# A change to a kernel

A Trainium2 kernel in Tile for eight cores. Each change is traced through the code before it is run; then its result is given, and at the end why.

## The inputs

From the reference program:

~~~python
D_MODEL = 1024
BATCH = 1
SEQ = 1024
DEPTH = 1
N_BRANCH = 3
A_WIDTH = D_MODEL
A_GROUPS = 4
A_CHUNK = 128
B_HEADS = 8
B_HEAD_DIM = 64
B_WIDTH = B_HEADS * B_HEAD_DIM
Q_BLOCK = 128
C_HEADS = 8
C_HEAD_DIM = 64
C_WIDTH = C_HEADS * C_HEAD_DIM
C_DECAY_LORA = 64
C_AAA_LORA = 64
C_MV_LORA = 32
C_GATE_LORA = 128
C_GN_EPS = 64e-5
D_FF = ((8 * D_MODEL // 3 + 255) // 256) * 256
A_COLS = 2 * A_WIDTH
B_COLS = 3 * B_WIDTH + B_HEADS
C_COLS = 3 * C_WIDTH + C_DECAY_LORA + C_AAA_LORA + C_GATE_LORA
G_COLS = N_BRANCH * D_MODEL
IN_COLS = A_COLS + B_COLS + C_COLS + G_COLS
IN_SPLITS = (A_COLS, A_COLS + B_COLS, A_COLS + B_COLS + C_COLS)
B_SPLITS = (B_WIDTH, 2 * B_WIDTH, 3 * B_WIDTH)
C_SPLITS = (C_WIDTH, 2 * C_WIDTH, 3 * C_WIDTH, 3 * C_WIDTH + C_DECAY_LORA,
            3 * C_WIDTH + C_DECAY_LORA + C_AAA_LORA)
NORM_EPS = 1e-6
LN_EPS = 1e-5
kernel_name = 'hybrid_gated_gmlp_fox_rwkv7'
_first_inputs = setup_float32
_narrow_inputs = setup_float32
~~~

The reference program's inputs, by name, type and shape, before any split over the cores:

~~~text
x: bfloat16 [1, 1024, 1024]
norm_mix: bfloat16 [1, 1024]
w_in: bfloat16 [1, 1024, 8456]
gate_bias: bfloat16 [1, 3, 1024]
a_ln_g: bfloat16 [1, 1024]
a_ln_b: bfloat16 [1, 1024]
a_w_s: bfloat16 [1, 4, 128, 128]
a_b_s: bfloat16 [1, 4, 128]
b_f_bias: bfloat16 [1, 8]
c_mu: bfloat16 [1, 1792]
c_w0: bfloat16 [1, 512]
c_w_up: bfloat16 [1, 64, 512]
c_a0: bfloat16 [1, 512]
c_a_up: bfloat16 [1, 64, 512]
c_g_up: bfloat16 [1, 128, 512]
c_k_k: bfloat16 [1, 512]
c_k_a: bfloat16 [1, 512]
c_r_k: bfloat16 [1, 8, 64]
c_lnx_g: bfloat16 [1, 512]
c_lnx_b: bfloat16 [1, 512]
c_v0: bfloat16 [0, 512]
c_v_down: bfloat16 [0, 512, 32]
c_v_up: bfloat16 [0, 32, 512]
p_a: bfloat16 [1, 1024, 1024]
p_b: bfloat16 [1, 512, 1024]
p_c: bfloat16 [1, 512, 1024]
w_out: bfloat16 [1, 1024, 1024]
norm_ffn: bfloat16 [1, 1024]
w_gate_up: bfloat16 [1, 1024, 5632]
w_down: bfloat16 [1, 2816, 1024]
norm_final: bfloat16 [1024]
~~~

## The kernel

This version passes the check below. Parts that the changes do not touch are left out, as marked.

~~~python
import contextlib
import numpy as np
import ml_dtypes
import concourse.bass as bass
from concourse import mybir
BF = mybir.dt.bfloat16
F32 = mybir.dt.float32
AF = mybir.ActivationFunctionType
ALU = mybir.AluOpType
AX = ("core_a", "core_b", "hbm")
GRP = [list(range(8))]
B0, C0, G0 = 2048, 3592, 5384
EM05 = 0.6065306597126334
def input_shard_spec():
    d1 = (None, AX)
    return {
        "c_w0": d1, "c_a0": d1, "c_k_k": d1, "c_k_a": d1, "c_lnx_g": d1, "c_lnx_b": d1,
        "c_r_k": (None, AX, None), "b_f_bias": d1,
        "c_w_up": (None, None, AX), "c_a_up": (None, None, AX), "c_g_up": (None, None, AX),
    }
def _tables():
    p = np.arange(128)
# ... lines 23 to 46 left out
def kernel(tc, ins, outs):
    nc = tc.nc
    V, S, G, T, DQ = nc.vector, nc.scalar, nc.gpsimd, nc.tensor, nc.sync
    tab, off = _tables()
    tabd = nc.inline_tensor(tab, name="ctab")
    NOSYNC = mybir.DependencyInfo(mybir.DependencyClass.NoSync, mybir.DependencyReason.DATA)
    SYNC = mybir.DependencyInfo(mybir.DependencyClass.Sync, mybir.DependencyReason.DATA)
    def act(out, in_, f, **kw):
        return S.activation(out, in_, f, **kw)
    def after(a, b):
        tc.add_manual_dep(a.ins, b.ins.name, NOSYNC, reason="table order")
    with contextlib.ExitStack() as es:
# ... lines 59 to 62 left out
        p1 = s1.enter_context(tc.sbuf_pool(name="p1", bufs=1))
# ... lines 64 to 66 left out
        def bank(dt=F32, tag="cr"):
            return ps.tile([128, 512 if dt == F32 else 1024], dt, tag=tag, name=tag, bufs={"cr": 3, "sb": 2, "fl": 1, "nt": 2}[tag])
        def fbank(dt=F32):
            return bank(dt, "fl")
        def nbank(dt=F32):
            return bank(dt, "nt")
        C = cp.tile([128, tab.shape[1]], BF, name="ctab_s")
        def cst(k):
            o, n = off[k]
            return C[:, o:o + n]
        def t1(n, w=512, dt=BF, tag=None, **kw):
            return p1.tile([128, w], dt, name=n, tag=tag or n, **kw)
        xo = cp.tile([128, 1024], BF, name="xo")
        rx_u = cp.tile([128, 8, 128], BF, name="rx_u")
        rx_v = cp.tile([128, 8, 128], BF, name="rx_v")
        rx_g = cp.tile([128, 8, 384], BF, name="rx_g")
        rx_yb = cp.tile([128, 8, 64], BF, name="rx_yb")
        rx_yc = cp.tile([64, 8, 128], BF, name="rx_yc")
        asT = cp.tile([128, 512], BF, name="asT")
        vec = cp.tile([128, 40], F32, name="vec")
        vom = cp.tile([128, 40], F32, name="vom")
        vhf = cp.tile([128, 40], F32, name="vhf")
        sc = cp.tile([128, 8], F32, name="sc")
        up = cp.tile([128, 8, 128], BF, name="up")
        vp = cp.tile([128, 8, 128], BF, name="vp")
        gp = cp.tile([128, 8, 384], BF, name="gp", tag="gp")
        payb = cp.tile([128, 8, 64], BF, name="payb")
        payc = cp.tile([64, 1024], BF, name="payc")
        xT = p0.tile([128, 8, 1024], BF, name="xT")
        Wlo = p0.tile([128, 8, 256], BF, name="Wlo")
        WF = p0.tile([128, 8, 1], BF, name="WF")
        W5 = p0.tile([128, 8, 320], BF, name="W5")
        WU = p0.tile([128, 8, 704], BF, name="WU")
        wup = p1.tile([128, 64], BF, name="wup")
        gupw = p1.tile([128, 64], BF, name="gupw")
        stg = p1.tile([40, 128], BF, name="stg")
        fbt = p1.tile([1, 1], BF, name="fbt")
        bsr = p1.tile([1, 512], BF, name="bsr")
        win = ins["w_in"][0].rearrange("(k p) n -> p k n", p=128)
        x = ins["x"][0]
        DQ.dma_start(out=C[:, 0:128], in_=tabd[:, 0:128])
        stga = p1.tile([10, 128], BF, name="stga")
        DQ.dma_start(out=stga[0:8, :], in_=ins["norm_mix"][0].rearrange("(k p) -> k p", p=128))
        DQ.dma_start(out=stga[8:10, :], in_=ins["c_mu"][0, 1536:1792].rearrange("(k p) -> k p", p=128))
        xtags = ["ar", "bmat", "kmat", "R1", "WZ"]
        xin = []
        for i in range(8):
            xin.append(p1.tile([128, 1024], BF, tag=xtags[i % 5], name="xin"))
        for i in range(4):
            DQ.dma_start(out=xin[i][:], in_=x[i * 128:(i + 1) * 128, :])
        DQ.dma_start(out=xo[:], in_=x[bass.ds(pid * 128, 128), :])
        for i in range(4, 8):
            DQ.dma_start(out=xin[i][:], in_=x[i * 128:(i + 1) * 128, :])
        DQ.dma_start(out=Wlo[:], in_=win[:, :, C0 + 1536:C0 + 1792])
        for j, o in enumerate((C0 + 512, C0, C0 + 1024, B0, B0 + 512)):
            DQ.dma_start(out=W5[:, :, j * 64:(j + 1) * 64], in_=win[:, :, bass.ds(pid * 64 + o, 64)])
            if j == 1:
                cmu3 = ins["c_mu"][0, 0:1536].rearrange("(r j) -> r j", r=3)[:, bass.ds(pid * 64, 64)]
                DQ.dma_start(out=stg[7:10, :].rearrange("o (a j) -> o a j", a=2), in_=cmu3[:, None, :].to_broadcast([3, 2, 64]))
                DQ.dma_start(out=stg[10:13, :], in_=ins["gate_bias"][0].rearrange("b (k p) -> (b k) p", p=128)[bass.ds(pid * 3, 3), :])
                DQ.dma_start(out=WF[:], in_=win[:, :, bass.ds(pid + (B0 + 1536), 1)])
                DQ.dma_start(out=wup[0:64, :], in_=ins["c_w_up"][0])
                DQ.dma_start(out=wup[64:128, :], in_=ins["c_a_up"][0])
        DQ.dma_start(out=C[:, 128:], in_=tabd[:, 128:])
        DQ.dma_start(out=gupw[:], in_=ins["c_g_up"][0])
        DQ.dma_start(out=WU[:, :, 512:640], in_=win[:, :, bass.ds(pid * 128 + 1024, 128)])
        DQ.dma_start(out=WU[:, :, 640:704], in_=win[:, :, bass.ds(pid * 64 + (B0 + 1024), 64)])
        DQ.dma_start(out=WU[:, :, 0:128], in_=win[:, :, bass.ds(pid * 128, 128)])
        DQ.dma_start(out=WU[:, :, 128:512], in_=win[:, :, bass.ds(pid * 384 + G0, 384)])
        DQ.dma_start_transpose(out=asT[:, None, :], in_=ins["a_w_s"][0].rearrange("g t s -> (g t) s"))
        idt = cst("ident")
        V.memset(sc[:, 0:1], 1024e-6)
        V.memset(sc[:, 1:2], 64e-5)
        V.memset(sc[:, 2:3], 0.5 * float(np.log(65536.0)))
        V.memset(sc[:, 3:4], -0.5)
        V.memset(sc[:, 4:5], 1.0)
        eps6, epsg, kkb, mhalf, one1 = (sc[:, i:i + 1] for i in range(5))
        def rpow(dst, src, eps):
            G.tensor_scalar(out=dst, in0=src, scalar1=eps, scalar2=None, op0=ALU.add)
            G.tensor_tensor(out=dst, in0=dst, in1=mhalf, op=ALU.pow)
        for j, k in enumerate(("c_k_k", "c_w0", "c_a0", "c_k_a", "c_lnx_g", "c_lnx_b")):
            G.dma_start(out=stg[j:1 + j, :].rearrange("o (a j) -> o a j", a=2), in_=ins[k][0:1, None, :].to_broadcast([1, 2, 64]))
        G.dma_start(out=stg[6:7, :].rearrange("o (a j) -> o a j", a=2), in_=ins["c_r_k"][0][0:1, None, :].to_broadcast([1, 2, 64]))
        G.dma_start(out=stg[13:21, :], in_=ins["norm_ffn"][0].rearrange("(k p) -> k p", p=128))
        G.dma_start(out=fbt[:], in_=ins["b_f_bias"][0:1, :])
        G.dma_start(out=bsr[:], in_=ins["a_b_s"][0].rearrange("g t -> (g t)")[None, :])
        gm = cp.tile([128, 8], F32, name="gm")
        vn_ = ["kk", "w0", "a0", "ka", "lxg", "lxb", "rk", "mur", "muk", "muv"]
        ix = {n: 10 + i for i, n in enumerate(vn_)}
        def vc(n, t=vec):
            return t[:, ix[n]:ix[n] + 1]
        gffn = vec[:, 23:31]
        def sl(h):
            return slice(64 * h, 64 * h + 64)
        def cs(g):
            return slice(64 * g, 64 * g + 64)
        def v3(t, b=64):
            return t[:].rearrange("p (a b) -> p a b", b=b)
        xoT = p0.tile([128, 8, 128], BF, name="xoT")
        ssx = cp.tile([128, 24], F32, name="ssx")
        xs = xin[0:4] + [xo] + xin[4:8]
        smask = t1("smask")
        G.memset(smask[:], 1.0)
        G.memset(v3(smask)[:, :, 0:1], 0.0)
        e3 = p1.tile([128, 8, 65], BF, name="e3")
        G.memset(e3[:, :, 0:1], 1.0)
        wm = p1.tile([128, 512], BF, name="wm", tag="vnat")
        V.memset(wm[:], 0.0)
        xh = {}
        def sq_a(i):
            j = p1.tile([128, 1024], BF, tag="prT", name="sqa", bufs=2)
            act(j[:], xs[i][:], AF.Square, accum_out=ssx[:, i:i + 1])
        def sq_v(i):
            j = p1.tile([128, 1024], BF, tag="pr", name="sqv", bufs=2)
            V.scalar_tensor_tensor(out=j[:], in0=xs[i][:], scalar=1.0, in1=xs[i][:], op0=ALU.mult, op1=ALU.mult, accum_out=ssx[:, i:i + 1])
        def rstd(a, b):
            act(ssx[:, 9 + a:9 + b], ssx[:, a:b], AF.Ln, bias=eps6)
            act(ssx[:, 9 + a:9 + b], ssx[:, 9 + a:9 + b], AF.Exp, scale=-0.5)
        def scale(i, e=None):
            xh[i] = p1.tile([128, 1024], BF, tag="F%d" % (i % 4 + 1), name="xh")
            (e or V).tensor_scalar(out=xh[i][:], in0=xs[i][:], scalar1=ssx[:, 9 + i:10 + i], scalar2=None, op0=ALU.mult)
        pts = {}
        def trans(i, h, c):
            if h not in pts:
                pts[h] = [bank(BF, "sb"), bank(BF, "sb"), nbank(BF), nbank(BF)] if h == 0 else [bank(BF), bank(BF), bank(BF), fbank(BF)]
            for k in range(8):
                o = (k % 2) * 512 + c * 128
                T.transpose(pts[h][k // 2][:, o:o + 128], xh[i][:, k * 128:(k + 1) * 128], idt)
        def evac(h, k, e):
            src = pts[h][k // 2][:, (k % 2) * 512:(k % 2) * 512 + 512]
            dst = xT[:, k, h * 512:h * 512 + 512]
            if e == "a":
                act(dst, src, AF.Copy, scale=gm[:, k:k + 1])
            else:
                V.tensor_scalar(out=dst, in0=src, scalar1=gm[:, k:k + 1], scalar2=None, op0=ALU.mult)
        def hs_mm(j):
            p = bank()
            for k in range(8):
                for h in range(2):
                    T.matmul(p[sl(h), :], W5[:, k, j * 64:(j + 1) * 64], xT[:, k, h * 512:h * 512 + 512], start=(k == 0), stop=(k == 7))
            return p
        def hs_a(t, p, mu):
            act(t[:], p[:], AF.Copy, scale=vc(mu, vom))
        def hs_v(t, p, mu):
            V.scalar_tensor_tensor(out=t[:, 1:512], in0=p[:, 0:511], scalar=vc(mu), in1=t[:, 1:512], op0=ALU.mult, op1=ALU.add)
            V.scalar_tensor_tensor(out=t[64:128, 0:1], in0=p[0:64, 511:512], scalar=vc(mu)[0:64, :], in1=t[64:128, 0:1], op0=ALU.mult, op1=ALU.add)
        kT, rT, vT = t1("kT"), t1("rT"), t1("vT")
        kks, kkr, kkT = t1("kks"), t1("kkr"), t1("kkT")
        knb = t1("knb", dt=F32, tag="F4")
        kn = t1("kn", dt=F32, tag="F1")
        ld = t1("ld", dt=F32, tag="F2")
        cc_ = t1("cc_", dt=F32, tag="F3")
        ath, e2 = t1("ath"), t1("e2")
        eL = p1.tile([128, 8], F32, name="eL")
        fn = p1.tile([128, 8], F32, name="fn")
        fw = p1.tile([128, 40], F32, name="fw")
        fx = p1.tile([128, 8], F32, name="fx")
        kfb = p1.tile([128, 1], F32, name="kfb")
        ar = p1.tile([128, 8, 128], BF, name="ar", tag="ar")
        bT, kaT, kp, kf, bpos = t1("bT"), t1("kaT"), t1("kp"), t1("kf"), t1("bpos")
        lop = p1.tile([128, 2, 129], BF, name="lop")
        lall = p1.tile([128, 8, 258], BF, name="lall", tag="lall")
        qa = p1.tile([128, 1024], BF, name="qa")
        ka = p1.tile([128, 1024], BF, name="ka")
# ... lines 231 to 233 left out
        mupf = p1.tile([128, 256], F32, name="mupf")
        G.memset(mupf[:, 128:256], 1.0)
        BL = [p1.tile([128, 8, 64], BF, name="BL%d" % l) for l in range(1, 6)]
        idh = cst("identh")
        HG = [(h, g) for g in range(8) for h in range(2)]
        bmat = p1.tile([128, 8, 128], BF, name="bmat", tag="bmat")
        kmat = p1.tile([128, 8, 128], BF, name="kmat", tag="kmat")
        R1 = p1.tile([128, 8, 128], BF, name="R1", tag="R1")
        nat = {n: p1.tile([128, 8, 64], BF, name="nat" + n) for n in ("b", "k", "v")}
        bulk = []
        def ld_bulk(out, in_):
            d = DQ.dma_start(out=out, in_=in_)
            prev = bulk[0] if len(bulk) < 4 else bulk[-3]
            tc.add_manual_dep(d.ins, prev.ins.name, SYNC, reason="few loads in flight")
            bulk.append(d)
        def a2a(dst, src):
            with tc.collective(replica_groups=GRP, shared_outs=[dst], sems=1) as cc:
                (recv,) = cc.sems
                cc.remote_dma_broadcast_einops(dst, src, remote_sem=recv, rearrange="R p S f -> S p R f")
                cc.wait_inc(recv, 16, acquire=[dst])
        def m4(n):
            return cst(n)[:, None, :].to_broadcast([128, 4, 128])
        def mh(n):
            return cst(n)[:, None, :].to_broadcast([128, 4, 64])
        def cA(s):
            return slice(256 * s, 256 * s + 256)
        def gA(s):
            return slice(4 * s, 4 * s + 4)
        ET = mybir.EngineType
        wgu = ins["w_gate_up"][0].rearrange("(k p) n -> p k n", p=128)
        gus = []
        def load_gu(j, pool, tag):
            t = pool.tile([128, 8, 2, 512], BF, name="gu", tag=tag)
            w = 512 if j < 5 else 256
            for s_ in range(2):
                for k in range(0, 8, 4):
                    ld_bulk(t[:, k:k + 4, s_, 0:w], wgu[:, k:k + 4, 2816 * s_ + j * 512:2816 * s_ + j * 512 + w])
            gus.append(t)
        es.enter_context(tc.manual_schedule(engines={ET.PE, ET.Activation, ET.DVE, ET.Pool}))
        S.preload_act_table_set("natural_log_exp_and_others")
        V.memset(fx[:, 0:1], 0.0)
        pwm = bank()
        for i in range(6):
            T.matmul(pwm[:], wm[:, 0:128], wm[:], start=True, stop=True)
        pva = bank(BF)
        T.transpose(pva[:, 0:10], stga[:, :], idt[0:10, 0:10])
        for i in range(8):
            T.matmul(pwm[:], wm[:, 0:128], wm[:], start=True, stop=True)
        V.tensor_copy(vec[:, 0:10], pva[:, 0:10])
        V.tensor_scalar(out=vom[:, 8:10], in0=vec[:, 8:10], scalar1=-1.0, scalar2=1.0, op0=ALU.mult, op1=ALU.add)
        V.tensor_scalar(out=gm[:], in0=vec[:, 0:8], scalar1=32.0, scalar2=None, op0=ALU.mult)
        sq_a(0)
        sq_a(1)
        sq_v(2)
        rstd(0, 2)
        scale(0)
        scale(1)
        trans(0, 0, 0)
        trans(1, 0, 1)
        sq_a(3)
        rstd(2, 4)
        scale(2)
        scale(3)
        trans(2, 0, 2)
        trans(3, 0, 3)
        sq_v(5)
        sq_a(4)
        sq_a(6)
        for k in (0, 1):
            evac(0, k, "v")
        rstd(4, 7)
        sq_v(7)
        scale(4, G)
        scale(5)
        scale(6)
        pt = bank(BF, "sb")
        for k in range(8):
            T.transpose(pt[:, k * 128:(k + 1) * 128], xh[4][:, k * 128:(k + 1) * 128], idt)
        sq_a(8)
        trans(5, 1, 0)
        trans(6, 1, 1)
        for k in (2, 3):
            evac(0, k, "v")
        rstd(7, 9)
        for k in range(4, 8):
            evac(0, k, "a")
        V.tensor_tensor(out=xoT[:], in0=pt[:].rearrange("p (a b) -> p a b", b=128), in1=gm[:, :, None].to_broadcast([128, 8, 128]), op=ALU.mult)
        scale(7)
        scale(8)
        pl_ = bank(F32, "sb")
        for i in range(2):
            for k in range(8):
                T.matmul(pl_[:, i * 128:(i + 1) * 128], Wlo[:, k, i * 128:(i + 1) * 128], xoT[:, k, :], start=(k == 0), stop=(k == 7))
        trans(7, 1, 2)
        trans(8, 1, 3)
        for i in range(2):
            mu, om = vec[:, 8 + i:9 + i], vom[:, 8 + i:9 + i]
            pi = pl_[:, i * 128:(i + 1) * 128]
            act(lop[:, i, 0:128], pi, AF.Copy, scale=om)
            act(lop[:, i, 128:129], pi[:, 127:128], AF.Copy, scale=mu)
            V.scalar_tensor_tensor(out=lop[:, i, 1:128], in0=pi[:, 0:127], scalar=mu, in1=lop[:, i, 1:128], op0=ALU.mult, op1=ALU.add)
        with tc.collective(replica_groups=GRP, shared_outs=[lall[:]], sems=1) as cc:
            (recv,) = cc.sems
# ... lines 337 to 339 left out
        def fmm(t):
            for k in range(8):
                T.matmul(pf[:, t:t + 1], xT[:, k, t * 128:(t + 1) * 128], WF[:, k, :], start=(k == 0), stop=False)
            T.matmul(pf[:, t:t + 1], cst("ones")[0:1, :], fbt[:], start=False, stop=True)
        pv = bank(BF, "sb")
        T.transpose(pv[:, 0:21], stg[0:21, :], idt[0:21, 0:21])
        for t in range(4):
            fmm(t)
        for k in range(8):
            evac(1, k, "a" if k % 2 else "v")
        V.tensor_copy(vec[:, 10:31], pv[:, 0:21])
        V.tensor_scalar(out=vom[:, 10:31], in0=vec[:, 10:31], scalar1=-1.0, scalar2=1.0, op0=ALU.mult, op1=ALU.add)
        V.tensor_scalar(out=vhf[:, 10:31], in0=vec[:, 10:31], scalar1=0.5, scalar2=None, op0=ALU.mult)
        V.tensor_scalar(out=kfb[:], in0=vc("ka", vhf), scalar1=-1.0, scalar2=1.0, op0=ALU.mult, op1=ALU.add)
        for t in range(4, 8):
            fmm(t)
        V.tensor_copy(fn[:], pf[:, 0:8])
        act(fw[:, 0:8], fn[:], AF.Abs)
        act(fw[:, 0:8], fw[:, 0:8], AF.Exp, scale=-1.0)
        act(fw[:, 0:8], fw[:, 0:8], AF.Ln, bias=one1)
        S.preload_act_table_set("exp_and_others")
        streams = []
        def fill(us):
            while us > 0 and streams:
                try:
                    us -= next(streams[0])
                except StopIteration:
                    streams.pop(0)
        def drain(g):
            while g in streams:
                fill(0.01)
        def gelu2(dst, p, n):
            sqt = p1.tile([128, 4, 128], BF, name="gsq", bufs=2)
            sq = sqt[:, 0:n, :]
            act(sq, p, AF.Square, scale=0.044715 ** 0.5)
            V.scalar_tensor_tensor(out=sq, in0=sq, scalar=1.0, in1=p, op0=ALU.add, op1=ALU.mult)
            tht = p1.tile([128, 4, 128], BF, name="gth", bufs=2)
            th = tht[:, 0:n, :]
            act(th, sq, AF.Tanh, scale=(2.0 / np.pi) ** 0.5)
            V.scalar_tensor_tensor(out=dst, in0=th, scalar=1.0, in1=p, op0=ALU.add, op1=ALU.mult)
        def natural():
            pend = []
            def step(e):
                if pend:
                    pend.pop()()
                pend.append(e)
            for h in range(2):
# ... lines 387 to 391 left out
                def ev(p=p, hs=hs):
                    act(qa[0:64, hs], p[0:64, :], AF.Copy, scale=0.125)
                    act(ka[0:64, hs], p[64:128, :], AF.Copy)
                step(ev)
            vnat = p1.tile([128, 8, 64], BF, name="vnat", tag="vnat")
# ... lines 397 to 405 left out
                def ev(q=q, pq=pq):
                    gelu2(vp[:, 2 * q:2 * q + 2, :], pq[:, :, 0:128], 2)
                    act(vnat[:, q * 2:q * 2 + 2, :], pq[:, :, 128:192], AF.Copy)
                    if q == 3:
                        a2a(rx_v[:], vp[:])
                step(ev)
            for b in range(4):
                for h in range(2):
# ... lines 414 to 418 left out
                    def ev(b=b, h=h, p=p):
                        if b == 0:
                            gelu2(up[:, 4 * h:4 * h + 4, :], v3(p, 128), 4)
                            if h == 1:
                                a2a(rx_u[:], up[:])
                        else:
                            act(gp[:, 4 * h:4 * h + 4, (b - 1) * 128:b * 128], v3(p, 128), AF.Tanh, scale=0.5, bias=vhf[:, 19 + b:20 + b])
                            if b == 3 and h == 1:
                                a2a(rx_g[:], gp[:])
                    step(ev)
            step(None)
            s0.close()
            gup.append(es.enter_context(tc.sbuf_pool(name="gup", bufs=2, side="right", reuse_waits="tile")))
            load_gu(0, gup[0], "gu")
            load_gu(1, gup[0], "gu")
        gup, box2 = [], []
        def attention():
            V.scalar_tensor_tensor(out=fw[:, 8:16], in0=fn[:], scalar=0.0, in1=fw[:, 0:8], op0=ALU.min, op1=ALU.subtract)
            V.tensor_tensor_scan(fx[:, 1:8], one1.to_broadcast([128, 7]), fw[:, 8:15], 0.0, op0=ALU.mult, op1=ALU.add)
            act(mupf[:, 0:128], cst("mup"), AF.Copy)
            pc_ = fbank()
            T.matmul(pc_[:, 0:8], mupf[:, 0:128], fw[:, 8:16], start=True, stop=False)
            T.matmul(pc_[:, 0:8], mupf[:, 128:256], fx[:], start=False, stop=True)
            yield 0.1
            c3n = p1.tile([128, 8, 4], BF, name="c3n")
            V.tensor_scalar(out=fw[:, 16:24], in0=pc_[:, 0:8], scalar1=-1.0, scalar2=None, op0=ALU.mult)
            for i in range(3):
                V.tensor_copy(c3n[:, :, i], fw[:, 16:24])
                if i < 2:
                    V.tensor_tensor(out=fw[:, 16:24], in0=fw[:, 16:24], in1=c3n[:, :, i], op=ALU.subtract)
            yield 0.3
            for h in range(2):
                p = nbank()
                for i in range(4):
                    T.matmul(p[64:67, i * 128:(i + 1) * 128], c3n[:, 4 * h + i, 0:3], idt, start=True, stop=True)
                yield 0.3
                act(ka[64:67, h * 512:h * 512 + 512], p[64:67, :], AF.Copy)
            sts, prs, prTs = {}, {}, {}
            vnat = box2[0]
            def scores(i):
                nk = (i + 1) * 128
                nb = (nk + 511) // 512
                st = p1.tile([128, 8], F32, name="st", bufs=4)
                sts[i] = st
                pbk = []
                for b in range(nb):
                    w = min(512, nk - b * 512)
                    p = bank(F32, "sb")
                    lastb = b == nb - 1
                    T.matmul(p[:, 0:w], qa[0:67, i * 128:(i + 1) * 128], ka[0:67, b * 512:b * 512 + w], start=True, stop=not lastb)
                    if lastb:
                        T.matmul(p[:, w - 128:w], idt, cst("mneg"), start=False, stop=True)
                    pbk.append((p, w))
                yield 0.264 * nb
                for b in range(nb):
                    p, w = pbk[b]
                    V.tensor_reduce(out=st[:, b:b + 1], in_=p[:, 0:w], axis=mybir.AxisListType.X, op=ALU.max, negate=True)
                if nb == 2:
                    V.tensor_tensor(out=st[:, 0:1], in0=st[:, 0:1], in1=st[:, 1:2], op=ALU.min)
                pr = p1.tile([128, 1024], BF, name="pr", bufs=2)
                prs[i] = pr
                for b in range(nb):
                    p, w = pbk[b]
                    act(pr[:, b * 512:b * 512 + w], p[:, 0:w], AF.Exp, bias=st[:, 0:1], accum_out=st[:, 3 + b:4 + b])
                if nb == 2:
                    V.tensor_tensor(out=st[:, 3:4], in0=st[:, 3:4], in1=st[:, 4:5], op=ALU.add)
                V.reciprocal(st[:, 5:6], st[:, 3:4])
            def probs(i):
                nk = (i + 1) * 128
                ptp = fbank(BF)
                pr = prs.pop(i)
                for b in range(i + 1):
                    T.transpose(ptp[:, b * 128:(b + 1) * 128], pr[:, b * 128:(b + 1) * 128], idt)
                    yield 0.066
                prT = p1.tile([128, 1024], BF, name="prT", bufs=2)
                prTs[i] = prT
                V.tensor_copy(prT[:, 0:nk], ptp[:, 0:nk])
            def outp(i):
                po = nbank()
                prT = prTs.pop(i)
                for b in range(i + 1):
                    T.matmul(po[:, 0:64], prT[:, b * 128:(b + 1) * 128], vnat[:, b, :], start=(b == 0), stop=(b == i))
                    yield 0.033
                act(payb[:, i, :], po[:, 0:64], AF.Copy, scale=sts.pop(i)[:, 5:6])
            for i in range(10):
                if i < 8:
# ... lines 505 to 509 left out
            a2a(rx_yb[:], payb[:])
        nst = natural()
        ast = attention()
        streams += [nst, ast]
        pk_ = hs_mm(0)
        hs_a(kT, pk_, "muk")
        fill(1.0)
        bulk.append(V.tensor_tensor(out=la4[:, 1:8, :, 0], in0=la4[:, 1:8, :, 0], in1=la4[:, 0:7, :, 128], op=ALU.add))
        pa_w = pl.tile([128, 8, 1024], BF, name="pa_w", tag="wa")
        pbc_w = pl.tile([128, 8, 1024], BF, name="pbc_w", tag="wbc")
        wo_w = pl.tile([128, 8, 1024], BF, name="wo_w", tag="wo")
# ... lines 521 to 523 left out
        lng = cp.tile([128, 1024], BF, name="lng")
        lnb = cp.tile([128, 1024], BF, name="lnb")
        nfin = cp.tile([128, 1024], BF, name="nfin")
        ld_bulk(lng[:], ins["a_ln_g"][0:1, :].to_broadcast([128, 1024]))
        ld_bulk(lnb[:], ins["a_ln_b"][0:1, :].to_broadcast([128, 1024]))
        ld_bulk(nfin[:], ins["norm_final"][None, :].to_broadcast([128, 1024]))
        l1v = lall[:].rearrange("p (h s q) c -> p h s q c", h=2, s=2)[:, :, :, :, 0:128]
        pa_, pw = fbank(), bank(F32, "sb")
        for h in range(2):
            T.matmul(pa_[sl(h), :], wup[64:128, :], l1[64:128, 4 * h:4 * h + 4, :], start=True, stop=True)
        for s in range(2):
            act(l1v[0:64, :, s], l1v[0:64, :, s], AF.Tanh)
            for h in range(2):
                T.matmul(pw[sl(h), cA(s)], wup[0:64, :], l1v[0:64, h, s], start=True, stop=True)
        hs_v(kT, pk_, "muk")
        V.tensor_scalar(out=kkr[:], in0=kT[:], scalar1=vc("kk"), scalar2=None, op0=ALU.mult)
        V.tensor_tensor(out=kks[:], in0=kkr[:], in1=kkr[:], op=ALU.mult)
        for s in range(2):
            act(ld[:, cA(s)], pw[:, cA(s)], AF.Tanh, scale=0.5, bias=vc("w0", vhf))
        act(ath[:], pa_[:], AF.Tanh, scale=0.5, bias=vc("a0", vhf))
        pk = bank()
        T.matmul(pk[:], cst("bones"), kks[:], start=True, stop=True)
        pr_ = hs_mm(1)
        act(kf[:], ath[:], AF.Identity, scale=vc("ka", vhf), bias=kfb[:])
        for s in range(2):
            V.tensor_scalar(out=ld[:, cA(s)], in0=ld[:, cA(s)], scalar1=-0.5 * EM05, scalar2=-0.5 * EM05, op0=ALU.mult, op1=ALU.add)
            V.tensor_tensor_scan(cc_[:, cA(s)], smask[:, cA(s)], ld[:, cA(s)], 0.0, op0=ALU.mult, op1=ALU.add)
            V.tensor_scalar(out=kn[:, cA(s)], in0=pk[:, cA(s)], scalar1=1e-24, scalar2=None, op0=ALU.max)
            G.tensor_tensor(out=knb[:, cA(s)], in0=kn[:, cA(s)], in1=mhalf.to_broadcast([128, 256]), op=ALU.pow)
            act(e2[:, cA(s)], cc_[:, cA(s)], AF.Exp, scale=-1.0)
            act(e3[:, gA(s), 1:65], v3(cc_)[:, gA(s)], AF.Exp)
        hs_a(rT, pr_, "mur")
        act(eL[:], v3(cc_)[:, :, 63], AF.Exp)
        G.tensor_tensor(out=kp[:], in0=kT[:], in1=kf[:], op=ALU.mult)
        pv_ = hs_mm(2)
        for s in range(2):
            V.tensor_tensor(out=kkT[:, cA(s)], in0=kkr[:, cA(s)], in1=knb[:, cA(s)], op=ALU.mult)
            V.scalar_tensor_tensor(out=bpos[:, cA(s)], in0=ath[:, cA(s)], scalar=1.0, in1=kkT[:, cA(s)], op0=ALU.add, op1=ALU.mult)
            V.tensor_tensor(out=bT[:, cA(s)], in0=bpos[:, cA(s)], in1=e2[:, cA(s)], op=ALU.mult)
            V.tensor_tensor(out=ar[:, gA(s), 0:64], in0=v3(kkT)[:, gA(s)], in1=e3[:, gA(s), 0:64], op=ALU.mult)
            if s == 0:
                hs_v(rT, pr_, "mur")
            V.tensor_tensor(out=ar[:, gA(s), 64:128], in0=v3(rT)[:, gA(s)], in1=e3[:, gA(s), 1:65], op=ALU.mult)
        hs_a(vT, pv_, "muv")
        fill(2.0)
        def chunkmm(lt, dst, mask, s):
            p = bank()
            for g in range(4):
                for h in range(2):
                    T.matmul(p[sl(h), g * 128:(g + 1) * 128], lt[sl(h), cs(s * 4 + g)], ar[sl(h), s * 4 + g, :], start=True, stop=True)
            V.tensor_tensor(out=dst[:, gA(s), :], in0=v3(p, 128), in1=m4(mask), op=ALU.mult)
        TT = p1.tile([128, 8, 64], BF, tag="TT", name="TT", bufs=2)
        Tm = p1.tile([128, 8, 64], BF, tag="Tm", name="Tm", bufs=2)
        for s in range(2):
            p = bank()
            for g in range(4):
                for h in range(2):
                    T.matmul(p[sl(h), cs(g)], ar[sl(h), s * 4 + g, 0:64], bT[sl(h), cs(s * 4 + g)], start=True, stop=True)
            chunkmm(bT, bmat, "mbcn", s)
            V.tensor_tensor(out=Tm[:, gA(s)], in0=v3(p)[:, 0:4], in1=mh("ml1"), op=ALU.mult)
            V.tensor_tensor(out=Tm[:, gA(s)], in0=Tm[:, gA(s)], in1=mh("identh"), op=ALU.add)
            V.tensor_tensor(out=TT[:, gA(s)], in0=bmat[:, gA(s), 0:64], in1=mh("mt0"), op=ALU.mult)
            V.tensor_tensor(out=TT[:, gA(s)], in0=TT[:, gA(s)], in1=mh("identh"), op=ALU.add)
            G.tensor_tensor(out=BL[0][:, gA(s)], in0=bmat[:, gA(s), 0:64], in1=mh("mt1"), op=ALU.mult)
            fill(0.5)
        for l in range(2, 6):
            G.tensor_tensor(out=BL[l - 1][:], in0=bmat[:, :, 0:64], in1=cst("mt%d" % l)[:, None, :].to_broadcast([128, 8, 64]), op=ALU.mult)
        box = []
        def rside():
            V.tensor_tensor(out=kaT[:], in0=kp[:], in1=e2[:], op=ALU.mult)
            hs_v(vT, pv_, "muv")
            for s_ in (1,):
                for (src, dst, sc_) in ((lambda h, g: ar[sl(h), g, 0:64], R1[:, :, 0:64], 1.0), (lambda h, g: bT[sl(h), cs(g)], nat["b"][:], -0.5)):
                    p = bank(BF, "sb")
                    for h, g in HG:
                        T.transpose(p[sl(h), cs(g)], src(h, g), idt[sl(h), sl(h)])
                    yield 0.27
                    act(dst, p[:, 0:512].rearrange("p (a b) -> p a b", b=64), AF.Copy, scale=sc_)
            vcT = t1("vcT", tag="vcT")
            pvc = bank(F32, "sb")
            T.matmul(pvc[:], cst("cen"), vT[:], start=True, stop=True)
            yield 0.27
            act(vcT[:], pvc[:], AF.Copy)
            for s in range(2):
                p = bank(F32, "sb")
                for g in range(4):
                    for h in range(2):
                        T.matmul(p[sl(h), g * 128:(g + 1) * 128], kaT[sl(h), cs(s * 4 + g)], ar[sl(h), s * 4 + g, :], start=True, stop=True)
                yield 0.3
                V.tensor_tensor(out=kmat[:, gA(s), :], in0=v3(p, 128), in1=m4("mbc"), op=ALU.mult)
# ... lines 614 to 645 left out
        def half_mm(dst, lf, rf, q, first):
            for g in range(4):
                for h in range(2):
                    gg = q * 4 + g
                    T.matmul(dst[sl(h), cs(g)], lf[sl(h), gg, :], rf[sl(h), gg, :], start=first, stop=first or g == 3)
        def evq(q, dst, src):
            if q == 0:
                V.tensor_copy(dst, src)
            else:
                act(dst, src, AF.Copy)
        def pq4(p):
            return p[:, 0:256].rearrange("p (a b) -> p a b", b=64)
        for l in range(5):
            X = p1.tile([128, 8, 64], BF, tag="X", name="X", bufs=2)
            TTn = p1.tile([128, 8, 64], BF, tag="TT", name="TT", bufs=2)
            Tn = p1.tile([128, 8, 64], BF, tag="Tm", name="Tm", bufs=2) if l < 4 else None
# ... lines 662 to 681 left out
        WZ = p1.tile([128, 8, 128], BF, name="WZ", tag="WZ")
        for gg in range(2):
            p = bank()
            for g in range(4):
                for h in range(2):
                    T.matmul(p[sl(h), g * 128:(g + 1) * 128], TT[sl(h), gg * 4 + g, :], R1[sl(h), gg * 4 + g, :], start=True, stop=True)
            evq(gg, WZ[:, gg * 4:gg * 4 + 4, :], v3(p, 128))
        fill(0.6)
        MT = p1.tile([128, 8, 64], BF, name="MT", tag="ath")
        QT = p1.tile([128, 8, 64], BF, name="QT", tag="kkT")
        Nx = p1.tile([128, 8, 128], F32, name="Nx", tag="lall")
        St = p1.tile([128, 8, 128], BF, name="St", tag="F1")
        Se = p1.tile([128, 64], BF, name="Se")
        G.memset(Nx[:, :, 64:128], 0.0)
        pM, pN, pQ = bank(), bank(), bank()
        for h in range(2):
            T.matmul(pM[sl(h), :], idt[sl(h), sl(h)], idh[sl(h), None, :].to_broadcast([64, 8, 64]), start=True, stop=False)
        for h, g in HG:
            T.matmul(pM[sl(h), cs(g)], WZ[sl(h), g, 0:64], nat["b"][sl(h), g, :], start=False, stop=(g == 7))
        act(MT[:], v3(pM), AF.Copy)
        for i, (h, g) in enumerate(HG):
            T.matmul(pN[sl(h), cs(g)], nat["k"][sl(h), g, :], nat["v"][sl(h), g, :], start=(i < 2), stop=False)
        for h, g in HG:
            T.matmul(pN[sl(h), cs(g)], nat["b"][sl(h), g, :], WZ[sl(h), g, 64:128], start=False, stop=(g == 7))
        V.tensor_tensor(out=Nx[:, :, 0:64], in0=v3(pN), in1=eL[:, :, None].to_broadcast([128, 8, 64]), op=ALU.mult)
        V.memset(St[:, 0, :], 0.0)
        V.tensor_copy(St[64:128, 0, 64:128], idh[64:128, :])
        for h in range(2):
            T.matmul(pQ[sl(h), :], idt[sl(h), sl(h)], ar[sl(h), :, 64:128], start=True, stop=False)
        for h, g in HG:
            T.matmul(pQ[sl(h), cs(g)], WZ[sl(h), g, 0:64], bmat[sl(h), g, 64:128], start=False, stop=(g == 7))
        act(QT[:], v3(pQ), AF.Copy)
        py, pz = bank(), bank(F32, "sb")
        for g in range(8):
            p = bank()
            for h in range(2):
                if g < 7 or h == 0:
                    T.matmul(p[sl(h), 0:128], MT[sl(h), g, :], St[sl(h), g, :], start=True, stop=True)
            if g < 7:
                V.scalar_tensor_tensor(out=St[:, g + 1, :], in0=p[:, 0:128], scalar=eL[:, g:g + 1], in1=Nx[:, g, :], op0=ALU.mult, op1=ALU.add)
            else:
                V.scalar_tensor_tensor(out=Se[64:128, :], in0=p[0:64, 0:64], scalar=eL[0:64, g:g + 1], in1=Nx[0:64, g, 0:64], op0=ALU.mult, op1=ALU.add)
            if g == 0:
                for i, (h, g_) in enumerate(HG):
                    T.matmul(py[sl(h), cs(g_)], nat["v"][sl(h), g_, :], kmat[sl(h), g_, 64:128], start=(i < 2), stop=False)
            elif g == 1:
                for i, (h, g_) in enumerate(HG):
                    T.matmul(py[sl(h), cs(g_)], WZ[sl(h), g_, 64:128], bmat[sl(h), g_, 64:128], start=False, stop=False)
            for h in range(2):
                T.matmul(py[sl(h), cs(g)], St[sl(h), g, 0:64], QT[sl(h), g, :], start=False, stop=(g == 7 and h == 0))
            T.matmul(pz[64:128, cs(g)], St[64:128, g, 64:128], QT[64:128, g, :], start=True, stop=True)
            fill(0.35)
        Zt = t1("Zt", tag="vcT")
        act(Zt[64:128, :], pz[64:128, :], AF.Copy)
        T.matmul(py[64:128, :], Se[64:128, :], Zt[64:128, :], start=False, stop=True)
        fill(0.6)
        ysq = t1("ysq", tag="kks")
        act(ysq[:], py[:], AF.Square)
        pvv = bank()
        T.matmul(pvv[:], cst("bones"), ysq[:], start=True, stop=True)
        yr = t1("yr", dt=F32, tag="F2")
        yq = t1("yq", dt=F32, tag="F3")
        yd = t1("yd", tag="kf")
        for s in range(2):
            V.tensor_scalar(out=yq[:, cA(s)], in0=pvv[:, cA(s)], scalar1=1.0 / 64, scalar2=64e-5, op0=ALU.mult, op1=ALU.add)
            G.tensor_tensor(out=yr[:, cA(s)], in0=yq[:, cA(s)], in1=mhalf.to_broadcast([128, 256]), op=ALU.pow)
        V.tensor_tensor(out=yd[:], in0=py[:], in1=gT[:], op=ALU.mult)
        fill(2.0)
        V.tensor_tensor(out=yd[:], in0=yd[:], in1=yr[:], op=ALU.mult)
        for h in range(2):
            V.tensor_tensor(out=payc[:, h * 512:h * 512 + 512], in0=yd[sl(h), :], in1=bon[sl(h), :], op=ALU.add)
        a2a(rx_yc[:], payc[:].rearrange("p (s f) -> p s f", f=128))
        drain(nst)
        drain(ast)
        gup = gup[0]
        V.tensor_tensor(out=v3(asT, 128), in0=v3(asT, 128), in1=m4("mup"), op=ALU.mult)
        vn = cp.tile([128, 1024], BF, name="vn")
        bst = cp.tile([128, 2, 6], F32, name="bst")
# ... lines 760 to 762 left out
        mv = cp.tile([128, 4], F32, name="mv")
        V.bn_aggr(mv[:, 0:2], bst[:].rearrange("p a b -> p (a b)"))
        rpow(mv[:, 3:4], mv[:, 1:2], 4e-5)
        V.tensor_scalar(out=vn[:], in0=rv, scalar1=mv[:, 0:1], scalar2=mv[:, 3:4], op0=ALU.subtract, op1=ALU.mult)
        V.tensor_tensor(out=vn[:], in0=vn[:], in1=lng[:], op=ALU.mult)
        V.tensor_tensor(out=vn[:], in0=vn[:], in1=lnb[:], op=ALU.add)
        yaT = cp.tile([128, 8, 128], BF, name="yaT", tag="up")
        for b in range(2):
            p = nbank()
            for i in range(4):
                k = b * 4 + i
                gs = slice((k // 2) * 128, (k // 2) * 128 + 128)
                T.matmul(p[:, i * 128:(i + 1) * 128], vn[:, k * 128:(k + 1) * 128], asT[:, gs], start=True, stop=False)
                T.matmul(p[:, i * 128:(i + 1) * 128], cst("ones")[0:1, :], bsr[:, gs], start=False, stop=True)
            V.scalar_tensor_tensor(out=yaT[:, b * 4:b * 4 + 4, :], in0=v3(p, 128), scalar=0.5, in1=rx_u[:, b * 4:b * 4 + 4, :], op0=ALU.mult, op1=ALU.mult)
        gt = rx_g[:].rearrange("p r (a b) -> p (r a) b", b=128)
        mrg = cp.tile([128, 8, 128], F32, name="mrg")
        mT = cp.tile([128, 8, 128], BF, name="mT", tag="vp")
        def pair(rx, name):
            t = cp.tile([128, 4, 128], BF, name=name)
            V.tensor_copy(t[0:64, :, :], rx[:, 0::2, :])
            act(t[64:128, :, :], rx[:, 1::2, :], AF.Copy)
            return t
        def branch(br, yt, w, nk):
            for n in range(2):
# ... lines 788 to 794 left out
                if br == 0:
                    V.scalar_tensor_tensor(out=mrg[:, ns, :], in0=gsl, scalar=1.0, in1=v3(p, 128), op0=ALU.add, op1=ALU.mult)
                else:
                    tmpm = cp.tile([128, 4, 128], F32, name="tmpm", tag="vn")
# ... lines 799 to 801 left out
        ybT = cp.tile([128, 4, 128], BF, name="ybT")
# ... lines 803 to 810 left out
        wd = p2.tile([128, 22, 1024], BF, name="wd")
        wdv = ins["w_down"][0].rearrange("(k p) n -> p k n", p=128)
        def load_wd(a, b):
            for k in range(a, b, 2):
                ld_bulk(wd[:, k:min(k + 2, b), :], wdv[:, k:min(k + 2, b), :])
# ... lines 816 to 819 left out
        x1 = p2.tile([128, 1024], F32, name="x1")
        ssq = p2.tile([128, 8], F32, name="ssq")
        junk = p2.tile([128, 1024], BF, name="junk")
# ... lines 823 to 833 left out
        def rms(o):
            V.tensor_scalar(out=ssq[:, o + 2:o + 3], in0=ssq[:, o:o + 1], scalar1=ssq[:, o + 1:o + 2], scalar2=1.0 / 1024, op0=ALU.add, op1=ALU.mult)
            rpow(ssq[:, o + 3:o + 4], ssq[:, o + 2:o + 3], 1e-6)
            return ssq[:, o + 3:o + 4]
        r2 = rms(0)
        h2 = p2.tile([128, 1024], BF, name="h2")
        V.tensor_scalar(out=h2[:], in0=x1[:], scalar1=r2, scalar2=None, op0=ALU.mult)
        h2T = p2.tile([128, 8, 128], BF, name="h2T")
# ... lines 842 to 851 left out
        aT = cp.tile([128, 22, 128], BF, name="aT", tag="gp")
        for j in range(6):
# ... lines 854 to 860 left out
            sg = p2.tile([128, 512], BF, tag="sg", name="sg", bufs=2)
# ... lines 862 to 873 left out
        ob = p2.tile([128, 1024], BF, name="ob")
        V.scalar_tensor_tensor(out=ob[:], in0=x1[:], scalar=r3, in1=nfin[:], op0=ALU.mult, op1=ALU.mult)
        every = pl.tile([128, 8, 1024], BF, name="every", tag="wa")
# ... lines 877 to 880 left out
        DQ.dma_start(out=outs[0][0].rearrange("(r p) f -> p r f", p=128), in_=every[:])
~~~

## The check

Each version is built for the chip and then run in the instruction-level simulator with its race detector on. The run must end, and the outputs must be finite and agree with the reference within bounds. A version can fail by a data race, a semaphore race, a deadlock, NaN or inf, wrong values, a read of memory that it has not written, or a refusal by the build. The simulator fills memory that was never written with NaN and refuses most reads of bytes that still belong to an earlier tile. Tile gives a tile its slot at its first write; tiles of one tag take their slots in the order in which the code first writes them, while other ready work may be reordered; a deadlock over slots is found when the kernel is built. The race detector takes semaphore waits and drains, with what follows from them, as order. Queue order serves between TensorE's matmuls and transposes, except in the row-tile case below; on another engine it does not order a compute instruction's write after an earlier compute instruction's read, whatever the distance. It also counts as data races, when nothing orders them, two engines on one PSUM bank and 32-partition quadrant, reads included; two matmuls from different row tiles of one tiling mode into one bank and quadrant; and two Pool instructions in which different Q7 cores both read or both write the same 16 partitions, the cores being counted from each operand's start partition. A wait on an engine's compute instruction covers its earlier compute instructions. Most reads of SBUF or PSUM bytes last written under another tensor's name are refused, padding included.

## Change 1, to the kernel above

~~~diff
--- before.py
+++ after.py
@@ -116,8 +116,8 @@
             DQ.dma_start(out=xin[i][:], in_=x[i * 128:(i + 1) * 128, :])
         DQ.dma_start(out=xo[:], in_=x[bass.ds(pid * 128, 128), :])
         for i in range(4, 8):
-            DQ.dma_start(out=xin[i][:], in_=x[i * 128:(i + 1) * 128, :])
-        DQ.dma_start(out=Wlo[:], in_=win[:, :, C0 + 1536:C0 + 1792])
+            xl = DQ.dma_start(out=xin[i][:], in_=x[i * 128:(i + 1) * 128, :])
+        after(DQ.dma_start(out=Wlo[:], in_=win[:, :, C0 + 1536:C0 + 1792]), xl)
         for j, o in enumerate((C0 + 512, C0, C0 + 1024, B0, B0 + 512)):
             DQ.dma_start(out=W5[:, :, j * 64:(j + 1) * 64], in_=win[:, :, bass.ds(pid * 64 + o, 64)])
             if j == 1:
@@ -212,8 +212,8 @@
             V.scalar_tensor_tensor(out=t[64:128, 0:1], in0=p[0:64, 511:512], scalar=vc(mu)[0:64, :], in1=t[64:128, 0:1], op0=ALU.mult, op1=ALU.add)
         kT, rT, vT = t1("kT"), t1("rT"), t1("vT")
         kks, kkr, kkT = t1("kks"), t1("kkr"), t1("kkT")
-        knb = t1("knb", dt=F32, tag="F4")
-        kn = t1("kn", dt=F32, tag="F1")
+        kn8 = p1.tile([128, 8], F32, name="kn8")
+        rn8 = p1.tile([128, 8], BF, name="rn8")
         ld = t1("ld", dt=F32, tag="F2")
         cc_ = t1("cc_", dt=F32, tag="F3")
         ath, e2 = t1("ath"), t1("e2")
@@ -272,7 +272,7 @@
         es.enter_context(tc.manual_schedule(engines={ET.PE, ET.Activation, ET.DVE, ET.Pool}))
         S.preload_act_table_set("natural_log_exp_and_others")
         V.memset(fx[:, 0:1], 0.0)
-        pwm = bank()
+        pwm = fbank()
         for i in range(6):
             T.matmul(pwm[:], wm[:, 0:128], wm[:], start=True, stop=True)
         pva = bank(BF)
@@ -296,6 +296,8 @@
         scale(3)
         trans(2, 0, 2)
         trans(3, 0, 3)
+        for i in range(10):
+            T.matmul(pwm[:], wm[:, 0:128], wm[:], start=True, stop=True)
         sq_v(5)
         sq_a(4)
         sq_a(6)
@@ -303,7 +305,7 @@
             evac(0, k, "v")
         rstd(4, 7)
         sq_v(7)
-        scale(4, G)
+        scale(4)
         scale(5)
         scale(6)
         pt = bank(BF, "sb")
@@ -315,6 +317,7 @@
         for k in (2, 3):
             evac(0, k, "v")
         rstd(7, 9)
+        S.preload_act_table_set("exp_and_others")
         for k in range(4, 8):
             evac(0, k, "a")
         V.tensor_tensor(out=xoT[:], in0=pt[:].rearrange("p (a b) -> p a b", b=128), in1=gm[:, :, None].to_broadcast([128, 8, 128]), op=ALU.mult)
@@ -354,10 +357,6 @@
         for t in range(4, 8):
             fmm(t)
         V.tensor_copy(fn[:], pf[:, 0:8])
-        act(fw[:, 0:8], fn[:], AF.Abs)
-        act(fw[:, 0:8], fw[:, 0:8], AF.Exp, scale=-1.0)
-        act(fw[:, 0:8], fw[:, 0:8], AF.Ln, bias=one1)
-        S.preload_act_table_set("exp_and_others")
         streams = []
         def fill(us):
             while us > 0 and streams:
@@ -433,6 +432,10 @@
             load_gu(1, gup[0], "gu")
         gup, box2 = [], []
         def attention():
+            S.preload_act_table_set("natural_log_exp_and_others")
+            act(fw[:, 0:8], fn[:], AF.Abs)
+            act(fw[:, 0:8], fw[:, 0:8], AF.Exp, scale=-1.0)
+            act(fw[:, 0:8], fw[:, 0:8], AF.Ln, bias=one1)
             V.scalar_tensor_tensor(out=fw[:, 8:16], in0=fn[:], scalar=0.0, in1=fw[:, 0:8], op0=ALU.min, op1=ALU.subtract)
             V.tensor_tensor_scan(fx[:, 1:8], one1.to_broadcast([128, 7]), fw[:, 8:15], 0.0, op0=ALU.mult, op1=ALU.add)
             act(mupf[:, 0:128], cst("mup"), AF.Copy)
@@ -541,23 +544,27 @@
         for s in range(2):
             act(ld[:, cA(s)], pw[:, cA(s)], AF.Tanh, scale=0.5, bias=vc("w0", vhf))
         act(ath[:], pa_[:], AF.Tanh, scale=0.5, bias=vc("a0", vhf))
-        pk = bank()
-        T.matmul(pk[:], cst("bones"), kks[:], start=True, stop=True)
+        pkt, pk = bank(F32, "sb"), bank()
+        for j in range(8):
+            T.matmul(pkt[:, j:j + 1], kks[sl(j // 4), (j % 4) * 128:(j % 4 + 1) * 128], cst("ones")[sl(j // 4), 0:1], start=True, stop=True)
+        V.tensor_scalar(out=kn8[:], in0=pkt[:, 0:8], scalar1=1e-24, scalar2=None, op0=ALU.max)
+        G.tensor_tensor(out=rn8[:], in0=kn8[:], in1=mhalf.to_broadcast([128, 8]), op=ALU.pow)
         pr_ = hs_mm(1)
         act(kf[:], ath[:], AF.Identity, scale=vc("ka", vhf), bias=kfb[:])
         for s in range(2):
             V.tensor_scalar(out=ld[:, cA(s)], in0=ld[:, cA(s)], scalar1=-0.5 * EM05, scalar2=-0.5 * EM05, op0=ALU.mult, op1=ALU.add)
             V.tensor_tensor_scan(cc_[:, cA(s)], smask[:, cA(s)], ld[:, cA(s)], 0.0, op0=ALU.mult, op1=ALU.add)
-            V.tensor_scalar(out=kn[:, cA(s)], in0=pk[:, cA(s)], scalar1=1e-24, scalar2=None, op0=ALU.max)
-            G.tensor_tensor(out=knb[:, cA(s)], in0=kn[:, cA(s)], in1=mhalf.to_broadcast([128, 256]), op=ALU.pow)
             act(e2[:, cA(s)], cc_[:, cA(s)], AF.Exp, scale=-1.0)
             act(e3[:, gA(s), 1:65], v3(cc_)[:, gA(s)], AF.Exp)
         hs_a(rT, pr_, "mur")
         act(eL[:], v3(cc_)[:, :, 63], AF.Exp)
         G.tensor_tensor(out=kp[:], in0=kT[:], in1=kf[:], op=ALU.mult)
+        for c in range(4):
+            for h in range(2):
+                T.matmul(pk[sl(h), c * 128:(c + 1) * 128], rn8[:, h * 4 + c:h * 4 + c + 1].to_broadcast([128, 64]), idt, start=True, stop=True)
         pv_ = hs_mm(2)
         for s in range(2):
-            V.tensor_tensor(out=kkT[:, cA(s)], in0=kkr[:, cA(s)], in1=knb[:, cA(s)], op=ALU.mult)
+            V.tensor_tensor(out=kkT[:, cA(s)], in0=kkr[:, cA(s)], in1=pk[:, cA(s)], op=ALU.mult)
             V.scalar_tensor_tensor(out=bpos[:, cA(s)], in0=ath[:, cA(s)], scalar=1.0, in1=kkT[:, cA(s)], op0=ALU.add, op1=ALU.mult)
             V.tensor_tensor(out=bT[:, cA(s)], in0=bpos[:, cA(s)], in1=e2[:, cA(s)], op=ALU.mult)
             V.tensor_tensor(out=ar[:, gA(s), 0:64], in0=v3(kkT)[:, gA(s)], in1=e3[:, gA(s), 0:64], op=ALU.mult)
@@ -735,16 +742,15 @@
         act(Zt[64:128, :], pz[64:128, :], AF.Copy)
         T.matmul(py[64:128, :], Se[64:128, :], Zt[64:128, :], start=False, stop=True)
         fill(0.6)
+        drain(nst)
         ysq = t1("ysq", tag="kks")
         act(ysq[:], py[:], AF.Square)
         pvv = bank()
         T.matmul(pvv[:], cst("bones"), ysq[:], start=True, stop=True)
         yr = t1("yr", dt=F32, tag="F2")
-        yq = t1("yq", dt=F32, tag="F3")
         yd = t1("yd", tag="kf")
-        for s in range(2):
-            V.tensor_scalar(out=yq[:, cA(s)], in0=pvv[:, cA(s)], scalar1=1.0 / 64, scalar2=64e-5, op0=ALU.mult, op1=ALU.add)
-            G.tensor_tensor(out=yr[:, cA(s)], in0=yq[:, cA(s)], in1=mhalf.to_broadcast([128, 256]), op=ALU.pow)
+        act(yr[:], pvv[:], AF.Ln, scale=1.0 / 64, bias=epsg)
+        act(yr[:], yr[:], AF.Exp, scale=-0.5)
         V.tensor_tensor(out=yd[:], in0=py[:], in1=gT[:], op=ALU.mult)
         fill(2.0)
         V.tensor_tensor(out=yd[:], in0=yd[:], in1=yr[:], op=ALU.mult)
~~~

### Trace

1. Hunks in order.
 - Load: the Wlo load gets a no-sync edge to the last `xin` load, both on `DQ`.
 - Tiles: `kn`/`knb` (tags F1, F4) go. `kn8` [128,8] F32 and `rn8` [128,8] BF come.
 - `pwm` moves from tag "cr" (3 banks) to "fl" (1 bank), and ten more warm-up matmuls follow `trans(3, 0, 3)`.
 - `scale(4, G)` becomes `scale(4)` on DVE.
 - Table preloads: `exp_and_others` comes right after `rstd(7, 9)`; the Abs/Exp/Ln on `fw[:, 0:8]` move into `attention()` behind a preload.
 - The norm of kk: a new "sb" bank `pkt`, eight one-column matmuls, DVE max, Pool pow on eight columns, then eight matmuls spreading `rn8` into `pk`, which is read by `kkT`.
 - Tail: an earlier `drain(nst)`, and `yr` by Ln and Exp on ACT in place of `yq` and a Pool pow.

2. Load hunk. `after(a, b)` calls `add_manual_dep(a.ins, b.ins.name, NOSYNC)`, with the later instruction first, as `ld_bulk` does. The loop leaves `xl` at i=7, already issued. The edge points backward in code, and nothing that the `xin[7]` load waits for depends on `Wlo`, first read by the `pl_` matmuls, so it adds no cycle.

3. Bank moves for `pwm`. Could "fl" be needed while `pwm` lives? Its matmuls number 6, 8 and now 10. The next printed "fl" tile is `fbank(BF)` in `trans(5, 1, 0)`, written later in PE program order. `pwm` is never read, so its release depends on PE work alone. `wm` (tag "vnat") is last read by the ten matmuls, well before `vnat` is written in `natural`. The "cr" tag holds `pva` and then the three tiles of `pts[1]`, one fewer than before. No wait cycle arises.

4. `scale(4)` on DVE. It writes `xh[4]` into tag F1, held by `xh[0]`, whose readers are the transposes of `trans(0, 0, 0)`. DVE waits for those. PE reaches the `xh[4]` transposes only after `trans(3, 0, 3)` and the ten matmuls, so neither engine waits on the other's future. `ssx[:, 13:14]` comes from `rstd(4, 7)`, which covers columns 13 to 15. Closed.

5. Table moves. After the early preload, printed ACT work up to the streams is Copy, in every set, then Tanh and gelu parts. Ln now runs inside `attention()`, after its own preload. A main-stream Tanh after attention starts would need another load; the Trainium skill's ScalarE page says the back end places a load before every activation that needs one. `fn` is written by `V.tensor_copy(fn[:], pf[:, 0:8])` before the streams exist, and the printed readers of `fw[:, 0:8]` lie in attention after the Ln. Parts of attention are left out; nothing there is guessed at.

6. "cr" slots around the norm. `pk` is created before `hs_mm(1)` but first written after it, so the write order is `pk_`, `pr_`, `pk`, `pv_`. `pk_` was last read by `hs_v(kT, pk_, "muk")`, ahead on DVE, so `pv_` finds a slot. Later, `pr_` ends in the s=0 pass and `pk` in the s=1 pass of the kkT loop; only `pv_` stays held until `rside`. The chunk loop therefore has two banks, as it did with the old order. No deadlock appears.

7. The matmuls into `pkt`, by hand: `T.matmul(pkt[:, j:j + 1], kks[sl(j // 4), (j % 4) * 128:(j % 4 + 1) * 128], cst("ones")[sl(j // 4), 0:1], ...)`.
 - j=0: stationary `kks[0:64, 0:128]`, K=64, M=128; moving `ones[0:64, 0:1]`; output column 0 over partitions 0 to 127.
 - j=3: rows 0:64, `kks[0:64, 384:512]`, column 3, partitions 0 to 127.
 - j=4: rows 64:128, `kks[64:128, 0:128]`, column 4, partitions 0 to 127.
 - j=7: rows 64:128, column 7.
 The operands start at partition 0 for j=0..3 and at 64 for j=4..7. These are the two row tiles of one tiling mode, 64 rows by 128 columns. Every output spans all four quadrants of the single `pkt` bank.

8. Is j=3 ordered before j=4? Both are PE instructions and no instruction between them waits. j=4 depends on `kks` and the constants, ready already for j=0, and its output column is disjoint from j=3's. The wait for DVE's `kn8` comes only after j=7. Queue order serves between TensorE's matmuls except across row tiles of one tiling mode that write one bank and quadrant. The Trainium skill's PSUM page says different row tiles may not access one bank at the same time, with synchronization left to software, and reports silently wrong sums at 1 to 2 columns per matmul; these have one. Tile gives two TensorE instructions queue order only, so it inserts no wait here. The pair is unordered in bank `pkt`, quadrants 0 to 3: a PSUM data race.

9. Do the other K=64 matmuls of the passing code share this shape? `chunkmm` writes `p[sl(h), ...]` from `lt[sl(h), ...]`: row tile h goes to partitions of half h, so quadrants differ. `pa_` takes only rows 64:128 and `pw` only rows 0:64, in separate banks. The last `py` matmul uses `Se[64:128, :]` into `py[64:128, :]`. In each, one quadrant sees one row tile. Step 7 breaks that pairing.

10. Spread matmuls into `pk`. Stationary `rn8[...]` broadcast to [128,64], moving `idt` [128,128], so K=128: one row tile. Output element (m, n) is `rn8[n, h*4+c]`, the rsqrt for token c*128+n and half h, the layout `kkT` needs. Outputs are disjoint and all start fresh. `kkT` then has one PSUM input and one SBUF input, which is legal. Whether `ones` is one on all 128 rows rests on `_tables`, left out.

11. Pool pow on `kn8`. Input, output and `mhalf` all start at partition 0, so each core stays on its own 16 partitions. PSUM is read by DVE only. Closed.

12. Tail. `act(yr[:], pvv[:], AF.Ln, scale=1.0 / 64, bias=epsg)` uses `sc[:, 1:2]`, set to 64e-5; Exp with scale -0.5 gives the same rsqrt, and `yr` is written before it is read. The early `drain(nst)` runs the remaining steps sooner, and the later one becomes empty.

13. Weighing. The slot, table and tail changes close on printed lines. The one fault is certain on every schedule: j=0..3 and j=4..7 write one bank and the same quadrants from different row tiles with nothing between. The values could still come out right in the simulator, so the expected first failure is the race detector's report on `pkt`.

Verdict before the run: it fails with a data race (chance of passing: 4 in 100).

### Result

The version failed with a data race.

~~~text
concourse.bass_interp.WorkerRaceCondition: Worker process crashed during simulation: 1 (exit code 1), 2 (exit code 1), 3 (exit code 1), 4 (exit code 1), 5 (exit code 1), 6 (exit code 1), 7 (exit code 1), 8 (exit code 1)
Worker 1 raised bass_rust.PsumBankConflict: PSUM bank conflict (core 0): PE WRITE(sb_590) and the earlier PE WRITE(sb_590) both use PSUM bank 4, partitions 0-31, and nothing orders them: the earlier instruction is PE instruction #432 and engine PE is only synchronized with PE instructions through #404. PSUM collision: two Tensor Engine matmuls from different row tiles (stationary operands at SBUF partitions 0 and 64, tiling mode 64x128) write the same PSUM bank quadrant (partitions 0-127 and 0-127) without ordering. The PE array runs different row tiles of one tiling mode concurrently; on trn2 [cut]
Prior Instruction I-595 :  PE Matmult out=[dt.float32@sb_590_set+3:[[512, 128], [1, 1]]] in=[dt.bfloat16@ctab_s_111_set+384:[[1536, 64], [1, 1]], dt.bfloat16@kks_205_set+384:[[512, 64], [1, 128]]] start_tensor_calc=True stop_tensor_calc=True tile_size=(64, 128) tile_position=(0, 0) ldweights=False  layer=timed_kernel
Current Instruction I-596 :  PE Matmult out=[dt.float32@sb_590_set+4:[[512, 128], [1, 1]]] in=[dt.bfloat16@ctab_s_111_set+98688:[[1536, 64], [1, 1]], dt.bfloat16@kks_205_set+32768:[[512, 64], [1, 128]]] start_tensor_calc=True stop_tensor_calc=True tile_size=(64, 128) tile_position=(64, 0) ldweights=False  layer=timed_kernel
Prior Instruction Traceback:
File "kernel.py", line 549, in kernel
T.matmul(pkt[:, j:j + 1], kks[sl(j // 4), (j % 4) * 128:(j % 4 + 1) * 128], cst("ones")[sl(j // 4), 0:1], start=True, stop=True)
~~~

## Trying a fix

Step 8 found this fault. I-595 is j=3 (`kks` partition 0, column 3 of `sb_590`, the bank of `pkt`) and I-596 is j=4 (partition 64, column 4). #432 is the earlier one, ordered only through #404; the printed message is cut.

~~~diff
--- before.py
+++ after.py
@@ -547,5 +547,5 @@
         pkt, pk = bank(F32, "sb"), bank()
         for j in range(8):
-            T.matmul(pkt[:, j:j + 1], kks[sl(j // 4), (j % 4) * 128:(j % 4 + 1) * 128], cst("ones")[sl(j // 4), 0:1], start=True, stop=True)
+            T.matmul(pkt[:, j:j + 1], kks[:, (j % 4) * 128:(j % 4 + 1) * 128], cst("bones")[:, 64 * (j // 4):64 * (j // 4) + 1], start=True, stop=True)
         V.tensor_scalar(out=kn8[:], in0=pkt[:, 0:8], scalar1=1e-24, scalar2=None, op0=ALU.max)
         G.tensor_tensor(out=rn8[:], in0=kn8[:], in1=mhalf.to_broadcast([128, 8]), op=ALU.pow)
~~~

All eight matmuls now take K=128, one row tile, so queue order serves. Columns 0 and 64 of `bones` select the halves; the old norm needs that block-diagonal table of ones, though `_tables` is left out. No tile or bank is added, and the other half contributes finite values times zero. The remaining risks are faults hidden later: the BF rounding of `rn8`, its broadcast as stationary operand, and the changed tail. These look small on the printed lines. Chance of passing: 84 in 100.

The patched version passed the check.

The run confirms that the patch cures the fault: all eight matmuls now share one row tile, and the check passes. That agrees with the forecast's reading of columns 0 and 64 of `bones`, though `_tables` is left out. No wait, tile or bank is added. The patch gives up the half-row form, so each matmul also multiplies 64 rows by zero. One reading above needs mending: #432 is not ordered through #404; the message says that PE is synchronized with its own instructions only through #404, so nothing orders #432 before j=4. The patched version was not run on a chip.

## Why change 1 failed

The deciding rule is on the Trainium skill's PSUM page: different row tiles may not access one bank and quadrant at the same time, and software has to keep them apart. Before the change a single K=128 matmul, `T.matmul(pk[:], cst("bones"), kks[:], ...)`, made the sums in one row tile, so no such pair existed.

Results on a chip are at risk too: the same page records silently wrong sums at 1-2 columns per matmul for such pairs.

The trace in hindsight. Steps 7 and 8 decided it: the row tiles recounted per j, then the pair at the boundary found with queue order only. Both hold.

The patched version keeps the slot, table and tail changes that steps 3, 5, 6 and 12 closed, and its pass agrees with those steps in the simulator; no run tested any of them alone. Step 10's doubt about `ones` rests on the left-out `_tables`. The patched version no longer reads `ones` for this norm, so no run settles it. Step 5 leaned on partly unseen attention lines and said so.

To carry over. When a K=128 matmul is split into half-row matmuls, check that operands starting at different partitions (0 and 64) never write the same PSUM bank and quadrant without a wait or an explicit drain between; disjoint columns are not enough.
